# A change to a kernel

A Trainium2 kernel in Tile. Each change is traced through the code before it is run; then its result is given, and at the end why.

## The inputs

From the reference program:

~~~python
D_MODEL = 1024
BATCH = 1
SEQ = 512
DEPTH = 1
DEC_BATCH = 1
DEC_SEQ = 32
PAST_LEN = 1024
CHUNK = 64
Q_BLOCK = 128
DIFF_HEADS = 4
HEAD_DIM = 64
DIFF_WIDTH = DIFF_HEADS * 2 * HEAD_DIM
GMLP_GROUPS = 4
GMLP_CHUNK = 128
GMLP_GROUP_DIM = 128
GMLP_WIDTH = GMLP_GROUPS * GMLP_GROUP_DIM
MIX_WIDTH = DIFF_WIDTH + GMLP_WIDTH
IN_COLS = 3 * DIFF_WIDTH + 2 * GMLP_WIDTH
D_FF = 2816
N_MEM = 256
MEM_HEADS = 4
MEM_HEAD_DIM = D_MODEL // MEM_HEADS
LN_EPS = 1e-5
ALPHA = (2 * DEPTH) ** 0.25
BETA = (8 * DEPTH) ** -0.25
kernel_name = "hybrid_diffattn_gmlp_macaron_deepnorm_stream_step"
F32 = jnp.float32
_first_inputs = setup_inputs
_narrow_inputs = setup_inputs
~~~

The reference program's inputs, by name, type and shape:

~~~text
x_prompt: float32 [1, 512, 1024]
x_sample: float32 [1, 32, 1024]
cache_k: float32 [1, 1, 1024, 4, 2, 64]
cache_v: float32 [1, 1, 1024, 4, 128]
cache_mem_k: float32 [1, 1, 256, 4, 256]
cache_mem_v: float32 [1, 1, 256, 4, 256]
mem_prompt: float32 [1, 256, 1024]
ffn1_w_gu: float32 [1, 1024, 5632]
ffn1_w_down: float32 [1, 2816, 1024]
ln1_g: float32 [1, 1024]
ln1_b: float32 [1, 1024]
w_in: float32 [1, 1024, 2560]
lambda_q1: float32 [1, 64]
lambda_k1: float32 [1, 64]
lambda_q2: float32 [1, 64]
lambda_k2: float32 [1, 64]
subln_g: float32 [1, 128]
gmlp_ln_g: float32 [1, 512]
gmlp_ln_b: float32 [1, 512]
gmlp_ws: float32 [1, 4, 128, 128]
gmlp_bs: float32 [1, 4, 128]
w_out: float32 [1, 1024, 1024]
ln2_g: float32 [1, 1024]
ln2_b: float32 [1, 1024]
cross_wq: float32 [1, 1024, 1024]
cross_wk: float32 [1, 1024, 1024]
cross_wv: float32 [1, 1024, 1024]
cross_wo: float32 [1, 1024, 1024]
ln3_g: float32 [1, 1024]
ln3_b: float32 [1, 1024]
ffn2_w_gu: float32 [1, 1024, 5632]
ffn2_w_down: float32 [1, 2816, 1024]
ln4_g: float32 [1, 1024]
ln4_b: float32 [1, 1024]
~~~

## The kernel

This version passes the check below. Parts that the changes do not touch are left out, as marked.

~~~python
import math
from contextlib import ExitStack
import concourse.bass as bass
import concourse.tile as tile
from concourse import mybir
from concourse.masks import make_identity
from concourse._compat import with_exitstack
F32 = mybir.dt.float32
F32R = mybir.dt.float32r
I32 = mybir.dt.int32
AF = mybir.ActivationFunctionType
ALU = mybir.AluOpType
AX = mybir.AxisListType
P = 128
D_MODEL = 1024
NK = 8
NP_TOK = 512
NS_TOK = 32
T = NP_TOK + NS_TOK
HALF = 272
HALVES = ((0, HALF), (HALF, T))
TOK_TILES = ((0, 128), (128, 128), (256, 128), (384, 128), (512, 32))
PIECES = ((0, 6), (6, 14), (14, 22))
HEADS = 4
HD = 64
PAST = 1024
NMEM = 256
ALPHA = 2.0 ** 0.25
LAM_INIT = 0.2
EPS = 1e-5
SLOPES = [2.0 ** (-2 * (h + 1)) for h in range(HEADS)]
CH = 1024
def stream_order():
    order = []
    def ffn(tag):
        for lo, hi in PIECES:
            for m in range(lo, hi):
                order.append((tag + "g", m))
                order.append((tag + "u", m))
# ... lines 40 to 49 stand in the diff
    order.extend(("wv", i) for i in range(8))
    order.extend(("wk", m) for m in range(NK))
    order.extend(("wq", m) for m in range(NK))
    order.extend(("cmk", i) for i in range(2))
    order.extend(("cmv", i) for i in range(2))
    order.extend(("wo", m) for m in range(NK))
    ffn("ffn2")
    return order
def stream_size(e):
    return (e[2] - e[1]) * P if e[0].endswith("d") else CH
@with_exitstack
def layer_kernel(ctx, tc, d):
    nc = tc.nc
    V, S, G, PE, DMA = nc.vector, nc.scalar, nc.gpsimd, nc.tensor, nc.sync
    cnt = [0]
    def nm(s):
        cnt[0] += 1
        return f"{s}_{cnt[0]}"
    gp = ctx.enter_context(tc.tile_pool(name="gp", bufs=1))
    wp = ctx.enter_context(tc.tile_pool(name="wp", bufs=1))
    acc_pool = ctx.enter_context(tc.tile_pool(name="accp", bufs=2, space=bass.MemoryType.PSUM))
    aux_pool = ctx.enter_context(tc.tile_pool(name="auxp", bufs=4, space=bass.MemoryType.PSUM))
    def acc():
        return acc_pool.tile([P, 2, 512], F32, tag="acc", name=nm("acc"))
    def aux():
        return aux_pool.tile([P, 512], F32, tag="aux", name=nm("aux"))
    def t1(dt=F32):
        return gp.tile([P, HALF], dt, tag="t1", name=nm("t1"), bufs=10)
    def tiny(w=8, dt=F32):
        return gp.tile([P, w], dt, tag="tiny", name=nm("tiny"), bufs=24)
    order = stream_order()
# ... lines 81 to 97 left out
    def emit_split(upto):
        while state["split"] < min(upto, len(order)):
# ... lines 100 to 105 left out
            else:
                hi = wp.tile([P, CH], F32R, tag="whi", name=nm("whi"), bufs=4)
                lo = wp.tile([P, CH], F32R, tag="wlo", name=nm("wlo"), bufs=4)
# ... lines 109 to 114 left out
    def chunks(key, n=1, ahead=1):
        i = state["next"]
        assert order[i][0] == key, (order[i], key)
        state["next"] = i + n
        emit_raw(i + n + 2)
        emit_split(i + n + ahead)
        return [split.pop(j) for j in range(i, i + n)]
    def mm3(ps, cols, wh, wl, xh, xl, first, last):
        for p_, (a, b) in zip(ps, cols):
            PE.matmul(p_, lhsT=wh, rhs=xh[:, a:b], start=first, stop=False)
        for p_, (a, b) in zip(ps, cols):
            PE.matmul(p_, lhsT=wh, rhs=xl[:, a:b], start=False, stop=False)
        for p_, (a, b) in zip(ps, cols):
            PE.matmul(p_, lhsT=wl, rhs=xh[:, a:b], start=False, stop=last)
    def proj(ps, cols, ch, xh, xl, nk):
        wh, wl = ch
        for k in range(nk):
            ks = slice(k * P, (k + 1) * P)
            mm3(ps, cols, wh[:, ks], wl[:, ks], xh[k], xl[k], k == 0, k == nk - 1)
    def const(shape, dt=F32, name=None):
        return gp.tile(shape, dt, name=nm(name or "const"))
    lnp = const([P, 64], name="lnp")
    XH = [gp.tile([P, T], F32R, name=nm("xh")) for _ in range(NK)]
    XL = [gp.tile([P, T], F32R, name=nm("xl")) for _ in range(NK)]
    D = [gp.tile([P, T], F32, name=nm("res")) for _ in range(NK)]
    emit_raw(1)
    for k in range(NK):
        DMA.dma_start(out=D[k], in_=d["xT"][k])
        if k == 0:
            emit_raw(2)
    DMA.dma_start(out=lnp, in_=d["lnp"])
    for k in range(NK):
        S.activation(XH[k], D[k], AF.Copy)
# ... lines 148 to 155 stand in the diff
    G.memset(ones128, 1.0 / 128.0)
    c1024 = const([P, 1], name="c1024")
    G.memset(c1024, 1.0 / 1024.0)
    def rsqrt_cols(v, n, w=P):
        nv, y, t = tiny(), tiny(8, I32), tiny()
        V.tensor_scalar(out=nv[:w, :n], in0=v[:w, :n], scalar1=-0.5, scalar2=None, op0=ALU.mult)
        V.tensor_scalar(
            out=y[:w, :n], in0=v[:w, :n].bitcast(I32), scalar1=-0.5, scalar2=1597463007.0,
            op0=ALU.mult, op1=ALU.add,
        )
        yf = y[:w, :n].bitcast(F32)
        for _ in range(3):
            V.tensor_tensor(out=t[:w, :n], in0=yf, in1=nv[:w, :n], op=ALU.mult)
            V.tensor_tensor(out=t[:w, :n], in0=t[:w, :n], in1=yf, op=ALU.mult)
            y2 = tiny()
            V.scalar_tensor_tensor(
                out=y2[:w, :n], in0=t[:w, :n], scalar=1.5, in1=yf, op0=ALU.add, op1=ALU.mult
            )
            yf = y2[:w, :n]
        return yf
    class PostNorm:
# ... lines 177 to 183 stand in the diff
            dm = D[m][:, a:b]
            V.scalar_tensor_tensor(out=dm, in0=dm, scalar=self.alpha, in1=ps, op0=ALU.mult, op1=ALU.add)
            if m == 0:
                sp = aux()
                PE.matmul(sp[:, :n], lhsT=ones128, rhs=dm, start=True, stop=True)
                self.shift[hf] = sp
            V.tensor_tensor(out=dm, in0=dm, in1=self.shift[hf][:, :n], op=ALU.subtract)
            sq = t1()
# ... lines 192 to 224 stand in the diff
                out=v[:, :nt], in0=q, scalar=EPS, in1=mm[:, :nt], op0=ALU.add, op1=ALU.subtract
            )
            r = rsqrt_cols(v, nt)
            nb = tiny()
            V.scalar_tensor_tensor(
                out=nb[:, :nt], in0=mu, scalar=-1.0, in1=r, op0=ALU.mult, op1=ALU.mult
            )
            out = []
            for col in (r, nb):
                dg = t1()
# ... lines 235 to 241 stand in the diff
                PE.matmul(bp[:, :n], lhsT=ones, rhs=dg, start=True, stop=True)
                out.append(bp)
            R = out[0]
            B = t1()
            S.activation(B, out[1][:, :n], AF.Copy)
            for m in range(NK):
                dm = D[m][:, a:b]
                gi = self.idx * 16 + m
                gc, bc = lnp[:, gi : gi + 1], lnp[:, gi + 8 : gi + 9]
                V.tensor_tensor(out=dm, in0=dm, in1=R[:, :n], op=ALU.mult)
# ... lines 252 to 276 left out
    def both(ch, xh, xl, nk):
        ps = acc()
        proj([ps[:, 0, :HALF], ps[:, 1, :HALF]], HALVES, ch, xh, xl, nk)
        return ps[:, :, :HALF]
    def first_four(keys, xh, xl):
        chs, pss = [], []
        for hf in range(2):
            for j in range(4):
                if hf == 0:
                    chs.append(chunks(keys[j])[0])
                if j % 2 == 0:
                    pss.append(acc())
                proj([pss[-1][:, j % 2, :HALF]], [HALVES[hf]], chs[j], xh, xl, NK)
                yield j, hf, pss[-1][:, j % 2, :HALF]
    def v3(t_):
        return t_.rearrange("p (h n) -> p h n", n=HALF)
    def ffn(tag, ln, split_start):
        with tc.tile_pool(name=nm("ffn"), bufs=1) as fp:
            H_bufs = 16
            def gate_up(hh, hl, pg, pu):
                n = hh.shape[1]
                sg, ht = (fp.tile([P, T], F32, tag="ft", name=nm("ft"), bufs=6) for _ in range(2))
                sv, hv = (t_[:, :n].rearrange("p (h n) -> p h n", n=HALF) for t_ in (sg, ht))
# ... lines 300 to 303 left out
            for pi, (lo, hi) in enumerate(PIECES):
                hhs, hls = [], []
                for m in range(lo, hi):
                    hhs.append(fp.tile([P, T], F32R, tag="H", name=nm("H"), bufs=H_bufs))
                    hls.append(fp.tile([P, T], F32R, tag="H", name=nm("H"), bufs=H_bufs))
# ... lines 309 to 324 left out
                nk = hi - lo
                if pi < len(PIECES) - 1:
                    for m in range(NK):
                        ps = both(chunks(tag + "d")[0], hhs, hls, nk)
                        V.scalar_tensor_tensor(
                            out=v3(D[m]), in0=v3(D[m]), scalar=ALPHA if pi == 0 else 1.0, in1=ps,
                            op0=ALU.mult, op1=ALU.add,
                        )
                else:
                    proj_into_norm(tag + "d", hhs, hls, nk, ln)
# ... lines 335 to 343 stand in the diff
        def neg_abs(dst, w, pats):
            ti = t2(I32)
            for p0, p1, b_ in pats:
                G.iota(ti[p0:p1, :w], pattern=[[-1, w]], base=b_, channel_multiplier=1)
            V.tensor_copy(dst, ti[:, :w])
            V.scalar_tensor_tensor(out=dst, in0=dst, scalar=-1.0, in1=dst, op0=ALU.mult, op1=ALU.min)
        neg_abs(base, 512, [(0, P, 384)])
        G.memset(base[0:64, 448:512], -1e30)
        for c, w in enumerate((512, 512, NS_TOK)):
            neg_abs(base_s[c], w, [(32 * j, 32 * j + 32, PAST - 512 * c) for j in range(4)])
        lam4 = t1()[:, : 4 * HD]
        DMA.dma_start(out=lam4, in_=d["lam"].partition_broadcast(P))
# ... lines 356 to 366 left out
        V.tensor_tensor(out=nlam, in0=le[:, 1:2], in1=le[:, 0:1], op=ALU.subtract)
        V.tensor_scalar(out=nlam, in0=nlam, scalar1=-LAM_INIT, scalar2=None, op0=ALU.add)
        gcol = mp.tile([P, 1], F32, name="gcol")
        DMA.dma_start(out=gcol, in_=d["subln"])
        V.tensor_scalar(out=gcol, in0=gcol, scalar1=1.0 - LAM_INIT, scalar2=None, op0=ALU.mult)
        cvec = mp.tile([P, 1], F32, name="cvec")
        slope_s = []
        G.memset(cvec, 1.0)
        for j in (1, 3):
            G.tensor_copy(cvec[32 * j : 32 * j + 32], nlam[32 * j : 32 * j + 32])
        for pr in range(2):
            s_ = mp.tile([P, 1], F32, name=f"slope_s{pr}")
# ... lines 379 to 385 stand in the diff
        )
        grow = mp.tile([P, 512], F32, name="grow")
        brow = mp.tile([P, 512], F32, name="brow")
        bsr = mp.tile([P, 4, P], F32, name="bsr")
        DMA.dma_start(out=grow, in_=d["glng"].partition_broadcast(P))
        DMA.dma_start(out=brow, in_=d["glnb"].partition_broadcast(P))
        DMA.dma_start(out=bsr, in_=d["gbs"].partition_broadcast(P))
        wst = t2()
        DMA.dma_start(out=wst, in_=d["gws"])
# ... lines 395 to 399 left out
        wsh = mp.tile([P, 4, P], F32R, name="wsh")
        wsl = mp.tile([P, 4, P], F32R, name="wsl")
        wsf = wst.rearrange("p (g t) -> p g t", g=4)
        S.activation(wsh, wsf, AF.Copy)
        V.tensor_tensor(out=wsl, in0=wsf, in1=wsh.bitcast(F32), op=ALU.subtract)
        O = [mp.tile([P, T], F32, name=nm("o")) for _ in range(HEADS)]
        M = mp.tile([P, 4, T], F32, name="M")
        GT = mp.tile([P, 5, 512], F32, name="GT")
# ... lines 408 to 414 stand in the diff
        def q_out(h, qk, ps, cs):
            qs = 0.125 / SLOPES[h]
            qh, ql = qk[0], qk[1]
            S.activation(v3(qh[:, cs]), ps, AF.Copy, scale=qs)
            V.scalar_tensor_tensor(
                out=v3(ql[:, cs]), in0=ps, scalar=qs, in1=v3(qh[:, cs]).bitcast(F32),
                op0=ALU.mult, op1=ALU.subtract,
            )
        def q_done(h, qk):
            hp = h % 2
            for m in range(2):
                rows = slice(64 * m, 64 * m + 64)
                c = 64 * hp + 32 * m
                for src, dst in zip(qk[:2], QS):
                    G.tensor_copy(dst[rows, hp, c : c + 32], src[rows, NP_TOK:T])
        def split_out(f, hi, lo, ps, cs):
            S.activation(v3(f[:, cs]), ps, AF.Copy)
            V.tensor_copy(hi[:, cs], f[:, cs])
            G.tensor_tensor(out=lo[:, cs], in0=f[:, cs], in1=hi[:, cs].bitcast(F32), op=ALU.subtract)
        def k_done(h, qk, kf):
            DMA.dma_start(out=d["kT"][h], in_=kf)
            kn = [mp.tile([P, NS_TOK], F32R, name=nm("kn"), tag="kn", bufs=4) for _ in range(2)]
# ... lines 437 to 473 stand in the diff
                bst = tiny()
                V.bn_stats(out=bst[:w, :6], in_=GT[:w, tt])
                V.bn_aggr(out=mv[:w, 2 * tt : 2 * tt + 2], in_=bst[:w, :6])
            G.memset(v, 1.0)
            mvv = mv[:, :10].rearrange("p (t s) -> p t s", s=2)
            V.tensor_scalar(out=v[:, :4], in0=mvv[:, :4, 1], scalar1=EPS, scalar2=None, op0=ALU.add)
            V.tensor_scalar(out=v[:NS_TOK, 4:5], in0=mv[:NS_TOK, 9:10], scalar1=EPS, scalar2=None, op0=ALU.add)
            r = rsqrt_cols(v, 5)
            for tt, (a, w) in enumerate(TOK_TILES):
                ge = GT[:w, tt]
# ... lines 484 to 491 left out
                vh, vl = t2(F32R), t2(F32R)
                S.activation(vh[:w], ge, AF.Copy)
                V.tensor_tensor(out=vl[:w], in0=ge, in1=vh[:w].bitcast(F32), op=ALU.subtract)
                pm = aux()
                pmv = pm.rearrange("p (g t) -> p g t", g=4)
                for g in range(4):
                    gs = slice(g * P, (g + 1) * P)
                    PE.matmul(pmv[:, g, :w], lhsT=vh[:w, gs], rhs=wsh[:w, g, :w], start=True, stop=False)
                    PE.matmul(pmv[:, g, :w], lhsT=vh[:w, gs], rhs=wsl[:w, g, :w], start=False, stop=False)
                    PE.matmul(pmv[:, g, :w], lhsT=vl[:w, gs], rhs=wsh[:w, g, :w], start=False, stop=True)
                V.tensor_tensor(out=M[:, :, a : a + w], in0=pmv[:, :, :w], in1=bsr[:, :, :w], op=ALU.add)
        ALL = slice(0, T)
        def head_proj(h):
# ... lines 505 to 526 stand in the diff
                    [mp.tile([P, 2, 256], F32R, tag="aT", name=nm("aT"), bufs=6) for _ in range(hf + 1)]
                    for _ in range(2)
                ]
                for i in (2 * hf, 2 * hf + 1):
                    n = P * (i + 1)
                    sc = [aux(), aux()]
                    for m in range(2):
                        rows = slice(64 * m, 64 * m + 64)
                        qc = slice(i * P, i * P + P)
# ... lines 536 to 539 left out
                    nmx, sm, rc = tiny(), tiny(), tiny()
# ... lines 541 to 545 left out
                    for m in range(2):
                        S.activation(
                            e[m][:, :n], e[m][:, :n], AF.Exp, bias=nmx[:, m : m + 1], scale=-1.0,
                            accum_out=sm[:, m : m + 1],
                        )
                    V.reciprocal(out=rc[:, :2], in_=sm[:, :2])
                    V.tensor_tensor(out=rc[:, 2:3], in0=rc[:, 1:2], in1=nlam, op=ALU.mult)
                    V.tensor_scalar(
                        out=e[0][:, :n], in0=e[0][:, :n], scalar1=rc[:, 0:1], scalar2=None, op0=ALU.mult
                    )
                    V.scalar_tensor_tensor(
# ... lines 557 to 587 stand in the diff
        SW = (512, 512, NS_TOK)
        def sample_scores(pr):
            ck = chunks("ck", 2)
            E = [t2(), t2(), t1()]
            mx = tiny()
            for c, n in enumerate(SW):
                sp = aux()
                for hp in range(2):
# ... lines 596 to 609 left out
            nmx, sm, rc = tiny(), tiny(), tiny()
            V.tensor_reduce(out=nmx[:, :1], in_=mx[:, :3], axis=AX.X, op=ALU.min)
            for c, n in enumerate(SW):
                S.activation(
                    E[c][:, :n], E[c][:, :n], AF.Exp, bias=nmx[:, :1], scale=-1.0, accum_out=sm[:, c : c + 1]
                )
            V.tensor_reduce(out=sm[:, 3:4], in_=sm[:, :3], axis=AX.X, op=ALU.add)
            V.reciprocal(out=rc[:, :1], in_=sm[:, 3:4])
# ... lines 618 to 637 stand in the diff
                S.activation(h_, p_[:w, :n], AF.Copy)
                V.tensor_tensor(out=l_, in0=p_[:w, :n], in1=h_.bitcast(F32), op=ALU.subtract)
# ... lines 640 to 675 stand in the diff
                bp = aux()
                PE.matmul(bp[:, : b - a], lhsT=ones, rhs=dg[:, a:b], start=True, stop=True)
                V.scalar_tensor_tensor(
                    out=O[h][:, a:b], in0=O[h][:, a:b], scalar=gcol, in1=bp[:, : b - a],
                    op0=ALU.mult, op1=ALU.mult,
                )
        def u_proj(g):
# ... lines 683 to 715 stand in the diff
        st1 = sample_scores(1)
        gating()
        u_proj(0)
        u_proj(1)
        sample_pv(1, st1)
        for h in range(2, 4):
            sub_norm(h)
        u_proj(2)
        u_proj(3)
        for k in range(NK):
            src = O[k] if k < 4 else M[:, k - 4]
# ... lines 727 to 729 left out
    with tc.tile_pool(name="cross", bufs=1) as cp:
        def t3(dt=F32):
            return cp.tile([P, 512], dt, tag="t3", name=nm("t3"), bufs=8)
        def ptile():
            return cp.tile([P, 512], F32R, tag="pt", name=nm("pt"), bufs=10)
        def qt():
            return cp.tile([P, T], F32R, tag="cq", name=nm("cq"), bufs=16)
        MTH, MTL = [], []
        mk_mem = chunks("mem", 2)
        for i in range(2):
            raw = mk_mem[i][0]
            for j in range(2):
                a, b = qt(), qt()
                src = raw[:, j * 512 : (j + 1) * 512]
# ... lines 744 to 750 left out
        for c in range(2):
            chs = chunks("wv", 4)
            cs = slice(c * 512, (c + 1) * 512)
            for mt in range(2):
                ps = acc()[:, 0]
                for k in range(NK):
                    wh, wl = (t_[:, (k % 2) * 512 : (k % 2) * 512 + 512] for t_ in chs[k // 2])
                    xh, xl = (t_[k][:, mt * P : (mt + 1) * P] for t_ in (MTH, MTL))
# ... lines 759 to 777 left out
        for t_ in QC:
            G.memset(t_.bitcast(F32), 0.0)
        q = {}
        def q_proj(m):
            qh, ql = qt(), qt()
            ps = both(chunks("wq")[0], XH, XL, NK)
            S.activation(v3(qh), ps, AF.Copy, scale=0.0625)
            V.scalar_tensor_tensor(
                out=v3(ql), in0=ps, scalar=0.0625, in1=v3(qh).bitcast(F32), op0=ALU.mult, op1=ALU.subtract
            )
            h = m // 2
# ... lines 789 to 827 stand in the diff
            for b in range(2):
                a = (2 * hf + b) * P
                for dt_ in range(2):
                    kk = 2 * h + dt_
                    for j, (q_, k_) in enumerate(((0, MKH), (0, MKL), (1, MKH))):
                        PE.matmul(
# ... lines 834 to 841 stand in the diff
            for et in range(2):
                c = h * 256 + et * P
                for mt in range(2):
                    for j, (v_, p_) in enumerate(((MVH, pth), (MVH, ptl), (MVL, pth))):
                        PE.matmul(
                            po[:, et * 256 : (et + 1) * 256], lhsT=v_[mt][:, c : c + P],
                            rhs=p_[:, mt * 256 : (mt + 1) * 256],
                            start=mt == 0 and j == 0, stop=mt == 1 and j == 2,
                        )
            for et in range(2):
                kk = 2 * h + et
                src = po[:, et * 256 : (et + 1) * 256]
                cs = slice(256 * hf, 256 * hf + 256)
                S.activation(XH[kk][:, cs], src, AF.Copy)
                V.tensor_tensor(out=XL[kk][:, cs], in0=src, in1=XH[kk][:, cs].bitcast(F32), op=ALU.subtract)
        def sample_cross_scores():
            cmk = chunks("cmk", 2)
            ps = aux()
            for kk in range(NK):
                ms = slice((kk % 4) * NMEM, (kk % 4 + 1) * NMEM)
                for j, (q_, k_) in enumerate(((0, 0), (0, 1), (1, 0))):
                    PE.matmul(
# ... lines 864 to 871 stand in the diff
            po = aux()
            for kk in range(NK):
                h = kk // 2
                for mt in range(2):
                    for j, (v_, p_) in enumerate(((0, pth), (0, ptl), (1, pth))):
                        PE.matmul(
                            po[:, kk * NS_TOK : (kk + 1) * NS_TOK], lhsT=cmv[mt][v_][:, kk * P : (kk + 1) * P],
                            rhs=p_[:, mt * P + h * NS_TOK : mt * P + (h + 1) * NS_TOK],
                            start=mt == 0 and j == 0, stop=mt == 1 and j == 2,
                        )
            for kk in range(NK):
                src = po[:, kk * NS_TOK : (kk + 1) * NS_TOK]
# ... lines 884 to 889 left out
        for hf in range(2):
# ... lines 891 to 893 left out
        for hf in range(2):
# ... lines 895 to 897 left out
        for hf in range(2):
            cross_values(0, hf)
            cross_scores(2, hf)
        for hf in range(2):
# ... lines 902 to 910 left out
def pack(inputs):
    import numpy as np
    def a(name):
        return np.asarray(inputs[name])
    x = np.concatenate([a("x_prompt")[0], a("x_sample")[0]], 0)
    xT = np.ascontiguousarray(x.T).reshape(NK, P, T)
    def mtile(w, c0):
        k = w.shape[0] // P
# ... lines 919 to 924 stand in the diff
    sq = {"wout": a("w_out")[0], "wk": a("cross_wk")[0], "wq": a("cross_wq")[0], "wo": a("cross_wo")[0]}
    wv = a("cross_wv")[0]
    dff = dn["ffn1"].shape[0]
    ckT = a("cache_k")[0, 0].transpose(1, 2, 3, 0).reshape(HEADS, P, PAST)
    cv = a("cache_v")[0, 0]
    cmkT = a("cache_mem_k")[0, 0].reshape(NMEM, D_MODEL).T.reshape(NK, P, NMEM)
    cmv = a("cache_mem_v")[0, 0].reshape(NMEM, D_MODEL)
    memT = a("mem_prompt")[0].T.reshape(NK, P, NMEM)
    def block(e):
        k = e[0]
        if k.startswith("ffn"):
            f, s = k[:4], k[4]
# ... lines 937 to 944 stand in the diff
            return ktile(wv, 512 * (e[1] // 4), e[1] % 4)
# ... lines 946 to 952 stand in the diff
            return cmkT[4 * e[1] : 4 * e[1] + 4].transpose(1, 0, 2).reshape(P, CH)
        if k == "cmv":
            return cmv[e[1] * P : (e[1] + 1) * P]
        raise KeyError(k)
    ws = np.concatenate([np.ascontiguousarray(block(e)).reshape(-1) for e in stream_order()])
    cols = [a(f"ln{i}_{s}")[0].reshape(NK, P).T for i in (1, 2, 3, 4) for s in "gb"]
    return {
        "xT": xT,
        "ws": ws,
        "lnp": np.ascontiguousarray(np.concatenate(cols, 1)),
        "lam": np.concatenate([a(n)[0] for n in ("lambda_q1", "lambda_k1", "lambda_q2", "lambda_k2")]),
        "subln": np.ascontiguousarray(a("subln_g")[0].reshape(P, 1)),
        "glng": np.ascontiguousarray(a("gmlp_ln_g")[0]),
        "glnb": np.ascontiguousarray(a("gmlp_ln_b")[0]),
        "gbs": np.ascontiguousarray(a("gmlp_bs")[0]),
        "gws": np.ascontiguousarray(a("gmlp_ws")[0].transpose(2, 0, 1).reshape(P, 4 * P)),
    }
# ... lines 970 to 976 stand in the diff
}
def kernel(**inputs):
    import numpy as np
    import concourse.bacc as bacc
    from concourse.bass_utils import run_bass_kernel_spmd as run
    nc = bacc.Bacc("TRN2", target_bir_lowering=False, num_devices=1, dynamic_dma_scratch_size=1024)
# ... lines 983 to 985 left out
        d[name] = nc.dram_tensor(f"in_{name}", arr.shape, mybir.dt.from_np(arr.dtype), kind="ExternalInput").ap()
    for name, shape in OUTS.items():
        d[name] = nc.dram_tensor(f"out_{name}", shape, F32, kind="ExternalOutput").ap()
    with tile.TileContext(nc) as tc:
        layer_kernel(tc, d)
    r = run(nc, [arrays], core_ids=[0])
# ... lines 992 to 998 stand in the diff
        y[:n].reshape(1, n, D_MODEL),
        y[n:].reshape(1, NS_TOK, D_MODEL),
        k[:n].reshape(1, 1, n, HEADS, 2, HD),
        v[:n].reshape(1, 1, n, HEADS, 2 * HD),
        mk.reshape(1, 1, NMEM, HEADS, 256),
        got["mv"].reshape(1, 1, NMEM, HEADS, 256),
        k[n:].reshape(1, 1, NS_TOK, HEADS, 2, HD),
        v[n:].reshape(1, 1, NS_TOK, HEADS, 2 * HD),
        got["vn"].reshape(1, 1, NS_TOK, HEADS, P),
    )
~~~

## The check

Each version is built for the chip and then run in the instruction-level simulator with its race detector on. The run must end, and the outputs must be finite and agree with the reference within bounds. A version can fail by a data race, a semaphore race, a deadlock, NaN or inf, wrong values, a read of memory that it has not written, or a refusal by the build. The simulator fills memory that was never written with NaN and refuses most reads of bytes that still belong to an earlier tile. Tile gives a tile its slot at its first write; tiles of one tag take their slots in the order in which the code first writes them, while other ready work may be reordered; a deadlock over slots is found when the kernel is built.

## Change 1, to the kernel above

~~~diff
--- before.py
+++ after.py
@@ -40,10 +40,10 @@
             for m in range(NK):
                 order.append((tag + "d", lo, hi, m))
     ffn("ffn1")
-    order.extend((("q", 0), ("k", 0), ("v", 0), ("q", 1)))
-    order.extend((("k", 1), ("v", 1), ("gv", 0), ("ck", 0), ("ck", 1)))
-    order.extend((("q", 2), ("k", 2), ("v", 2), ("gv", 1), ("cv", 0), ("cv", 1)))
-    order.extend((("q", 3), ("k", 3), ("v", 3), ("gv", 2), ("gv", 3), ("ck", 2), ("ck", 3)))
+    order.extend((("q", 0), ("k", 0), ("v", 0), ("v", 1)))
+    order.extend((("q", 1), ("k", 1), ("gv", 0), ("gv", 1), ("ck", 0), ("ck", 1)))
+    order.extend((("q", 2), ("k", 2), ("v", 2), ("v", 3), ("cv", 0), ("cv", 1)))
+    order.extend((("q", 3), ("k", 3), ("gv", 2), ("gv", 3), ("ck", 2), ("ck", 3)))
     order.extend((("u", 0), ("u", 1), ("cv", 2), ("cv", 3), ("u", 2), ("u", 3)))
     order.extend(("wout", m) for m in range(NK))
     order.extend(("mem", i) for i in range(2))
@@ -148,8 +148,6 @@
         V.tensor_tensor(out=XL[k], in0=D[k], in1=XH[k].bitcast(F32), op=ALU.subtract)
     identF = const([P, P], name="identF")
     make_identity(nc, identF)
-    identR = const([P, P], F32R, name="identR")
-    G.tensor_copy(identR, identF)
     ones = const([P, P], name="ones")
     G.memset(ones, 1.0)
     ones128 = const([P, P], name="ones128")
@@ -177,7 +175,7 @@
         def __init__(self, idx, alpha=1.0, last=False):
             self.idx, self.alpha, self.last = idx, alpha, last
             self.shift, self.s, self.q = {}, {}, {}
-            self.prev, self.tail = {}, {}
+            self.prev = {}
         def add(self, m, hf, ps):
             a, b = HALVES[hf]
             n = b - a
@@ -192,33 +190,33 @@
             S.activation(sq, dm, AF.Square)
             if m == 0:
                 self.prev[hf] = (dm, sq)
-            elif m == NK - 1:
-                self.tail[hf] = (dm, sq)
             else:
                 if m == 1:
                     self.s[hf], self.q[hf] = t1(), t1()
                     s0, q0 = self.prev.pop(hf)
                 else:
                     s0, q0 = self.s[hf], self.q[hf]
-                G.tensor_tensor(out=self.s[hf], in0=s0, in1=dm, op=ALU.add)
+                eng = V if m == NK - 1 else G
+                eng.tensor_tensor(out=self.s[hf], in0=s0, in1=dm, op=ALU.add)
                 G.tensor_tensor(out=self.q[hf], in0=q0, in1=sq, op=ALU.add)
         def finish(self, hf):
             a, b = HALVES[hf]
             n = b - a
-            starts = (0, 128, HALF - 128)
             nt = 3
             widths = (128, 128, HALF - 256)
             st = aux()
-            for o_, parts in ((0, (self.s[hf], self.tail[hf][0])), (nt, (self.q[hf], self.tail[hf][1]))):
-                for j, c in enumerate(starts):
-                    for i, t_ in enumerate(parts):
-                        PE.matmul(
-                            st[:, o_ + j : o_ + j + 1], lhsT=t_[:, c : c + P], rhs=c1024,
-                            start=i == 0, stop=i == 1,
-                        )
+            for i, t_ in enumerate((self.s[hf], self.q[hf])):
+                for j, w in enumerate(widths):
+                    PE.matmul(
+                        st[:w, 2 * j + i : 2 * j + i + 1], lhsT=t_[:, j * P : j * P + w], rhs=c1024,
+                        start=True, stop=True,
+                    )
             mq = tiny()
-            V.tensor_copy(mq[:, : 2 * nt], st[:, : 2 * nt])
-            mu, q = mq[:, :nt], mq[:, nt : 2 * nt]
+            G.memset(mq, 1.0)
+            V.tensor_copy(mq[:, :4], st[:, :4])
+            V.tensor_copy(mq[: widths[2], 4:6], st[: widths[2], 4:6])
+            mqv = mq[:, :6].rearrange("p (t s) -> p t s", s=2)
+            mu, q = mqv[:, :, 0], mqv[:, :, 1]
             mm, v = tiny(), tiny()
             V.tensor_tensor(out=mm[:, :nt], in0=mu, in1=mu, op=ALU.mult)
             V.scalar_tensor_tensor(
@@ -235,7 +233,7 @@
                 for j in range(nt):
                     w = widths[j]
                     V.tensor_scalar(
-                        out=dg[:, j * P : j * P + w], in0=identF[:, P - w :],
+                        out=dg[:, j * P : j * P + w], in0=identF[:, :w],
                         scalar1=col[:, j : j + 1], scalar2=None, op0=ALU.mult,
                     )
                 bp = aux()
@@ -335,9 +333,9 @@
     ffn("ffn1", PostNorm(0), False)
     with tc.tile_pool(name="mid", bufs=1) as mp:
         def t2(dt=F32):
-            return mp.tile([P, 512], dt, tag="t2", name=nm("t2"), bufs=8)
+            return mp.tile([P, 512], dt, tag="t2", name=nm("t2"), bufs=7)
         def tp(dt=F32):
-            return mp.tile([P, T], dt, tag="tp", name=nm("tp"), bufs=4)
+            return mp.tile([P, T], dt, tag="tp", name=nm("tp"), bufs=3)
         base = mp.tile([P, 512], F32, name="base")
         base_s = [mp.tile([P, 512], F32, name="base_s0"), mp.tile([P, 512], F32, name="base_s1"),
                   mp.tile([P, NS_TOK], F32, name="base_s2")]
@@ -379,7 +377,7 @@
             for j in range(2):
                 G.memset(s_[64 * j : 64 * j + 64], -SLOPES[2 * pr + j])
             slope_s.append(s_)
-        comb = mp.tile([P, 64], F32R, name="comb")
+        comb = mp.tile([P, 64], F32, name="comb")
         idv = identF.rearrange("p (h m q) -> p h m q", h=2, m=2)
         V.tensor_tensor(
             out=comb.rearrange("p (h q) -> p h q", h=2), in0=idv[:, :, 0], in1=idv[:, :, 1], op=ALU.add
@@ -408,7 +406,6 @@
         QS = [mp.tile([P, 2, P], F32R, name=nm("qs")) for _ in range(2)]
         for t_ in QS:
             G.memset(t_.bitcast(F32), 0.0)
-        SV = [[mp.tile([NS_TOK, P], F32R, name=nm("sv")) for _ in range(2)] for _ in range(HEADS)]
         KN, VT = {}, {}
         def qk_tiles():
             return [mp.tile([P, T], F32R, tag="qk", name=nm("qk"), bufs=8) for _ in range(4)]
@@ -437,37 +434,37 @@
             for t_, s_ in zip(kn, qk[2:]):
                 G.tensor_copy(t_, s_[:, NP_TOK:T])
             KN[h] = kn
-        def v_done(h, vf, vh, vl):
-            DMA.dma_start(out=d["vT"][h], in_=vf)
-            vt = [mp.tile([P, 4, P], F32R, tag="vt", name=nm("vt"), bufs=4) for _ in range(2)]
-            pn = aux()
-            for i, (src, dst) in enumerate(zip((vh, vl), vt)):
-                pt = aux()
-                for tt in range(4):
-                    ts = slice(tt * P, (tt + 1) * P)
-                    PE.matmul(pt[:, ts], lhsT=src[:, ts], rhs=identR, start=True, stop=True)
-                PE.matmul(pn[:NS_TOK, i * P : (i + 1) * P], lhsT=src[:, NP_TOK:T], rhs=identR, start=True, stop=True)
-                ptv = pt.rearrange("p (t e) -> p t e", t=4)
-                if i == 0:
-                    S.activation(dst, ptv, AF.Copy)
-                    S.activation(SV[h][0], pn[:NS_TOK, :P], AF.Copy)
-                else:
-                    V.tensor_copy(dst, ptv)
-                    V.tensor_copy(SV[h][1], pn[:NS_TOK, P : 2 * P])
-            VT[h] = vt
-        def gv_out(f, hi, lo, ps, cs):
-            S.activation(v3(f[:, cs]), ps, AF.Gelu_apprx_tanh)
-            V.tensor_copy(hi[:, cs], f[:, cs])
-            G.tensor_tensor(out=lo[:, cs], in0=f[:, cs], in1=hi[:, cs].bitcast(F32), op=ALU.subtract)
-        def gv_done(m, hi, lo):
-            pt, pn = aux(), aux()
+        def tok_major(ch, ps, tt):
+            a, w = TOK_TILES[tt]
+            for k in range(NK):
+                wh, wl = (c[:, (k % 4) * 256 : (k % 4) * 256 + 256] for c in ch[k // 4])
+                xh, xl = XH[k][:, a : a + w], XL[k][:, a : a + w]
+                PE.matmul(ps[:w], lhsT=xh, rhs=wh, start=k == 0, stop=False)
+                PE.matmul(ps[:w], lhsT=xh, rhs=wl, start=False, stop=False)
+                PE.matmul(ps[:w], lhsT=xl, rhs=wh, start=False, stop=k == NK - 1)
+        def v_tiles(pr, ch, tts):
+            vt = VT.setdefault(pr, [])
+            for n_, tt in enumerate(tts):
+                a, w = TOK_TILES[tt]
+                if n_ % 2 == 0:
+                    ps2 = acc()
+                ps = ps2[:, n_ % 2, :256]
+                tok_major(ch, ps, tt)
+                vf = t1()[:w, :256]
+                vh, vl = (mp.tile([P, 256], F32R, tag="vt", name=nm("vt"), bufs=14) for _ in range(2))
+                S.activation(vf, ps[:w], AF.Copy)
+                DMA.dma_start(out=d["v"][a : a + w, pr * 256 : (pr + 1) * 256], in_=vf)
+                V.tensor_copy(vh[:w], vf)
+                G.tensor_tensor(out=vl[:w], in0=vf, in1=vh[:w].bitcast(F32), op=ALU.subtract)
+                vt.append((vh, vl))
+        def gv_tiles(c):
+            ch = chunks("gv", 2)
             for tt, (a, w) in enumerate(TOK_TILES):
-                dst = pt[:, a : a + P] if tt < 4 else pn[:NS_TOK, :P]
-                PE.matmul(dst, lhsT=hi[:, a : a + w], rhs=identR, start=True, stop=False)
-                PE.matmul(dst, lhsT=lo[:, a : a + w], rhs=identR, start=False, stop=True)
-            ms = slice(m * P, (m + 1) * P)
-            V.tensor_copy(GT[:, :4, ms], pt.rearrange("p (t e) -> p t e", t=4))
-            V.tensor_copy(GT[:NS_TOK, 4, ms], pn[:NS_TOK, :P])
+                if tt % 2 == 0:
+                    ps2 = acc()
+                ps = ps2[:, tt % 2, :256]
+                tok_major(ch, ps, tt)
+                S.activation(GT[:w, tt, c * 256 : (c + 1) * 256], ps[:w], AF.Gelu_apprx_tanh)
         def gating():
             mv, v = tiny(16), tiny()
             for tt, (a, w) in enumerate(TOK_TILES):
@@ -505,22 +502,14 @@
             qk = qk_tiles()
             q_out(h, qk, both(chunks("q")[0], XH, XL, NK), ALL)
             q_done(h, qk)
-            kv_proj(h, qk)
-            return qk
-        def kv_proj(h, qk):
             kf = tp()
             split_out(kf, qk[2], qk[3], both(chunks("k")[0], XH, XL, NK), ALL)
             k_done(h, qk, kf)
-            vf, vh, vl = tp(), tp(F32R), tp(F32R)
-            split_out(vf, vh, vl, both(chunks("v")[0], XH, XL, NK), ALL)
-            v_done(h, vf, vh, vl)
-        def gv_proj(m):
-            f, hi, lo = tp(), tp(F32R), tp(F32R)
-            gv_out(f, hi, lo, both(chunks("gv")[0], XH, XL, NK), ALL)
-            gv_done(m, hi, lo)
+            return qk
         def attention(h, qh, ql, kh, kl):
             sl = SLOPES[h]
-            vt = VT[h]
+            vt = VT[h // 2]
+            hs = slice((h % 2) * P, (h % 2 + 1) * P)
             for hf in range(2):
                 nkt = 2 * hf + 2
                 aT = [
@@ -557,31 +546,23 @@
                         out=e[0][:, :n], in0=e[1][:, :n], scalar=rc[:, 2:3], in1=e[0][:, :n],
                         op0=ALU.mult, op1=ALU.add,
                     )
-                    ah, al = t2(F32R), t2(F32R)
-                    S.activation(ah[:, :n], e[0][:, :n], AF.Copy)
-                    V.tensor_tensor(
-                        out=al[:, :n], in0=e[0][:, :n], in1=ah[:, :n].bitcast(F32), op=ALU.subtract
-                    )
                     qo = (i % 2) * P
-                    for src, dst, eng in ((ah, aT[0], S), (al, aT[1], V)):
-                        pt = aux()
-                        for kt in range(i + 1):
-                            ks = slice(kt * P, (kt + 1) * P)
-                            PE.matmul(pt[:, ks], lhsT=src[:, ks], rhs=identR, start=True, stop=True)
-                        for u, dt_ in enumerate(dst):
-                            w = min(2, i + 1 - 2 * u)
-                            o_ = dt_[:, :w, qo : qo + P]
-                            i_ = pt[:, u * 256 : u * 256 + w * P].rearrange("p (k q) -> p k q", q=P)
-                            if eng is S:
-                                S.activation(o_, i_, AF.Copy)
-                            else:
-                                V.tensor_copy(o_, i_)
+                    pt = aux()
+                    for kt in range(i + 1):
+                        ks = slice(kt * P, (kt + 1) * P)
+                        PE.matmul(pt[:, ks], lhsT=e[0][:, ks], rhs=identF, start=True, stop=True)
+                    for u in range(hf + 1):
+                        w = min(2, i + 1 - 2 * u)
+                        th, tl = (aT[j][u][:, :w, qo : qo + P] for j in range(2))
+                        p_ = pt[:, u * 256 : u * 256 + w * P].rearrange("p (k q) -> p k q", q=P)
+                        S.activation(th, p_, AF.Copy)
+                        V.tensor_tensor(out=tl, in0=p_, in1=th.bitcast(F32), op=ALU.subtract)
                 po = aux()
                 for kt in range(nkt):
                     c0 = P if kt == nkt - 1 else 0
                     for j, (v_, a_) in enumerate(((0, 0), (0, 1), (1, 0))):
                         PE.matmul(
-                            po[:, c0:256], lhsT=vt[v_][:, kt], rhs=aT[a_][kt // 2][:, kt % 2, c0:256],
+                            po[:, c0:256], lhsT=vt[kt][v_][:, hs], rhs=aT[a_][kt // 2][:, kt % 2, c0:256],
                             start=kt == 0 and j == 0, stop=kt == nkt - 1 and j == 2,
                         )
                 V.tensor_copy(O[h][:, 256 * hf : 256 * hf + 256], po[:, :256])
@@ -618,20 +599,14 @@
             V.tensor_tensor(out=rc[:, 1:2], in0=rc[:, :1], in1=cvec, op=ALU.mult)
             pt, pn = aux(), aux()
             for c, n in enumerate(SW):
-                eh, el = (t2(F32R), t2(F32R)) if c < 2 else (t1(F32R), t1(F32R))
-                S.activation(eh[:, :n], E[c][:, :n], AF.Copy, scale=rc[:, 1:2])
-                V.scalar_tensor_tensor(
-                    out=el[:, :n], in0=E[c][:, :n], scalar=rc[:, 1:2], in1=eh[:, :n].bitcast(F32),
-                    op0=ALU.mult, op1=ALU.subtract,
+                V.tensor_scalar(
+                    out=E[c][:, :n], in0=E[c][:, :n], scalar1=rc[:, 1:2], scalar2=None, op0=ALU.mult
                 )
-                for kt in range(max(1, n // P)):
-                    w = min(n, P)
+                w = min(n, P)
+                for kt in range(n // w):
                     k0 = (4 * c + kt) * 64
                     dst = pt[:, k0 : k0 + 64] if c < 2 else pn[:NS_TOK, :64]
-                    for j, e_ in enumerate((eh, el)):
-                        PE.matmul(
-                            dst, lhsT=e_[:, kt * P : kt * P + w], rhs=comb, start=j == 0, stop=j == 1
-                        )
+                    PE.matmul(dst, lhsT=E[c][:, kt * P : kt * P + w], rhs=comb, start=True, stop=True)
             tT = [(t2(F32R), t1(F32R)) for _ in range(2)]
             for i_, p_, n, w in ((0, pt, 512, P), (1, pn, 64, NS_TOK)):
                 h_, l_ = tT[0][i_][:w, :n], tT[1][i_][:w, :n]
@@ -640,36 +615,42 @@
             return tT
         def sample_pv(pr, tT):
             cv = chunks("cv", 2)
-            po = aux()
+            po = aux()[:64, :256]
+            for kt in range(9):
+                for j, (v_, a_) in enumerate(((0, 0), (0, 1), (1, 0))):
+                    if kt < 8:
+                        lt = tT[a_][0][:, kt * 64 : (kt + 1) * 64]
+                        rt = cv[kt // 4][v_][:, (kt % 4) * 256 : (kt % 4 + 1) * 256]
+                    else:
+                        lt = tT[a_][1][:NS_TOK, :64]
+                        rt = VT[pr][4][v_][:NS_TOK]
+                    PE.matmul(po, lhsT=lt, rhs=rt, start=kt == 0 and j == 0, stop=kt == 8 and j == 2)
+            ob = t1()
+            S.activation(ob[:64, :256], po, AF.Copy)
+            pq = aux()
             for hp in range(2):
-                h = 2 * pr + hp
-                dst = po[:, hp * NS_TOK : (hp + 1) * NS_TOK]
-                for kt in range(9):
-                    for j, (v_, a_) in enumerate(((0, 0), (0, 1), (1, 0))):
-                        c = hp * NS_TOK
-                        if kt < 8:
-                            lt = cv[hp][v_][:, kt * P : (kt + 1) * P]
-                            rt = tT[a_][0][:, kt * 64 + c : kt * 64 + c + NS_TOK]
-                        else:
-                            lt = SV[h][v_]
-                            rt = tT[a_][1][:NS_TOK, c : c + NS_TOK]
-                        PE.matmul(dst, lhsT=lt, rhs=rt, start=kt == 0 and j == 0, stop=kt == 8 and j == 2)
+                r_ = slice(hp * NS_TOK, (hp + 1) * NS_TOK)
+                PE.matmul(
+                    pq[:, r_], lhsT=ob[r_, hp * P : (hp + 1) * P], rhs=identF[r_, r_], start=True, stop=True
+                )
             for hp in range(2):
-                V.tensor_copy(O[2 * pr + hp][:, NP_TOK:T], po[:, hp * NS_TOK : (hp + 1) * NS_TOK])
+                V.tensor_copy(O[2 * pr + hp][:, NP_TOK:T], pq[:, hp * NS_TOK : (hp + 1) * NS_TOK])
         def sub_norm(h):
             sq = tp()
             S.activation(sq, O[h], AF.Square)
             st = aux()
-            for j, c in enumerate((0, 128, 256, 384, 416)):
-                PE.matmul(st[:, j : j + 1], lhsT=sq[:, c : c + P], rhs=ones128[:, :1], start=True, stop=True)
+            for j, (c, w) in enumerate(TOK_TILES):
+                PE.matmul(st[:w, j : j + 1], lhsT=sq[:, c : c + w], rhs=ones128[:, :1], start=True, stop=True)
             v = tiny()
-            V.tensor_scalar(out=v[:, :5], in0=st[:, :5], scalar1=EPS, scalar2=None, op0=ALU.add)
+            G.memset(v, 1.0)
+            V.tensor_scalar(out=v[:, :4], in0=st[:, :4], scalar1=EPS, scalar2=None, op0=ALU.add)
+            V.tensor_scalar(out=v[:NS_TOK, 4:5], in0=st[:NS_TOK, 4:5], scalar1=EPS, scalar2=None, op0=ALU.add)
             r = rsqrt_cols(v, 5)
             dg = tp()
             for j in range(5):
                 w = P if j < 4 else NS_TOK
                 V.tensor_scalar(
-                    out=dg[:, j * P : j * P + w], in0=identF[:, P - w :], scalar1=r[:, j : j + 1],
+                    out=dg[:, j * P : j * P + w], in0=identF[:, :w], scalar1=r[:, j : j + 1],
                     scalar2=None, op0=ALU.mult,
                 )
             for a, b in HALVES:
@@ -683,33 +664,33 @@
             u = tp()
             S.activation(v3(u), both(chunks("u")[0], XH, XL, NK), AF.Gelu_apprx_tanh)
             G.tensor_tensor(out=M[:, g], in0=M[:, g], in1=u, op=ALU.mult)
-        QK = {0: qk_tiles(), 1: qk_tiles()}
-        kf, vf, vh, vl = tp(), tp(), tp(F32R), tp(F32R)
-        for j, hf, ps in first_four(["q", "k", "v", "q"], XH, XL):
-            ps = ps.rearrange("p (h n) -> p h n", h=1)
+        QK = {0: qk_tiles()}
+        kf = tp()
+        cq, ck_ = chunks("q")[0], chunks("k")[0]
+        cv_ = None
+        for hf in range(2):
             cs = slice(*HALVES[hf])
-            if j % 3 == 0:
-                q_out(j // 3, QK[j // 3], ps, cs)
-            elif j == 1:
-                split_out(kf, QK[0][2], QK[0][3], ps, cs)
-            else:
-                split_out(vf, vh, vl, ps, cs)
+            ps = acc()
+            for j, ch in enumerate((cq, ck_)):
+                proj([ps[:, j, :HALF]], [HALVES[hf]], ch, XH, XL, NK)
+            q_out(0, QK[0], ps[:, 0:1, :HALF], cs)
+            split_out(kf, QK[0][2], QK[0][3], ps[:, 1:2, :HALF], cs)
+            if hf == 0:
+                cv_ = chunks("v", 2)
+            v_tiles(0, cv_, (0, 1) if hf == 0 else (2, 3, 4))
         q_done(0, QK[0])
         k_done(0, QK[0], kf)
-        v_done(0, vf, vh, vl)
-        q_done(1, QK[1])
         attention(0, *QK[0])
-        kv_proj(1, QK[1])
-        gv_proj(0)
+        QK[1] = head_proj(1)
+        gv_tiles(0)
         attention(1, *QK[1])
         st0 = sample_scores(0)
         QK[2] = head_proj(2)
-        gv_proj(1)
+        v_tiles(1, chunks("v", 2), range(5))
+        sample_pv(0, st0)
         attention(2, *QK[2])
-        sample_pv(0, st0)
         QK[3] = head_proj(3)
-        gv_proj(2)
-        gv_proj(3)
+        gv_tiles(1)
         for h in range(2):
             sub_norm(h)
         attention(3, *QK[3])
@@ -789,39 +770,30 @@
             for src, dst in zip((qh, ql), QC):
                 G.tensor_copy(dst[:, m, 32 * h : 32 * h + 32], src[:, NP_TOK:T])
             q[m] = (qh, ql)
-        def softmax_split(ps, n_maps):
-            pv = ps[:, : n_maps * NMEM].rearrange("p (b m) -> p b m", m=NMEM)
+        def softmax_T(ps, n_maps):
+            n = n_maps * NMEM
+            pv = ps[:, :n].rearrange("p (b m) -> p b m", m=NMEM)
             mx, sm, rc = tiny(), tiny(), tiny()
             V.tensor_reduce(out=mx[:, :n_maps], in_=pv, axis=AX.X, op=ALU.max, negate=True)
-            e, ph, pl = t3(), t3(F32R), t3(F32R)
+            e = t3()
             for b in range(n_maps):
                 bs = slice(b * NMEM, (b + 1) * NMEM)
                 S.activation(
                     e[:, bs], ps[:, bs], AF.Exp, bias=mx[:, b : b + 1], scale=1.0, accum_out=sm[:, b : b + 1]
                 )
             V.reciprocal(out=rc[:, :n_maps], in_=sm[:, :n_maps])
+            pt = aux()
             for b in range(n_maps):
                 bs = slice(b * NMEM, (b + 1) * NMEM)
-                S.activation(ph[:, bs], e[:, bs], AF.Copy, scale=rc[:, b : b + 1])
-                V.scalar_tensor_tensor(
-                    out=pl[:, bs], in0=e[:, bs], scalar=rc[:, b : b + 1], in1=ph[:, bs].bitcast(F32),
-                    op0=ALU.mult, op1=ALU.subtract,
-                )
-            return ph, pl
-        def transposed(src, n_maps, eng):
-            pt = aux()
-            for b in range(n_maps):
+                V.tensor_scalar(out=e[:, bs], in0=e[:, bs], scalar1=rc[:, b : b + 1], scalar2=None, op0=ALU.mult)
                 for mt in range(2):
                     o_ = (mt * n_maps + b) * P
                     s_ = (b * 2 + mt) * P
-                    PE.matmul(pt[:, o_ : o_ + P], lhsT=src[:, s_ : s_ + P], rhs=identR, start=True, stop=True)
-            dst = ptile()
-            n = 2 * n_maps * P
-            if eng is S:
-                S.activation(dst[:, :n], pt[:, :n], AF.Copy)
-            else:
-                V.tensor_copy(dst[:, :n], pt[:, :n])
-            return dst
+                    PE.matmul(pt[:, o_ : o_ + P], lhsT=e[:, s_ : s_ + P], rhs=identF, start=True, stop=True)
+            th, tl = ptile(), ptile()
+            S.activation(th[:, :n], pt[:, :n], AF.Copy)
+            V.tensor_tensor(out=tl[:, :n], in0=pt[:, :n], in1=th[:, :n].bitcast(F32), op=ALU.subtract)
+            return th, tl
         PT = {}
         def cross_scores(h, hf):
             ps = aux()
@@ -834,8 +806,7 @@
                             ps[:, b * NMEM : (b + 1) * NMEM], lhsT=q[kk][q_][:, a : a + P], rhs=k_[:, kk],
                             start=dt_ == 0 and j == 0, stop=dt_ == 1 and j == 2,
                         )
-            ph, pl = softmax_split(ps, 2)
-            PT[h, hf] = transposed(ph, 2, S), transposed(pl, 2, V)
+            PT[h, hf] = softmax_T(ps, 2)
         def cross_values(h, hf):
             pth, ptl = PT.pop((h, hf))
             po = aux()
@@ -864,8 +835,7 @@
                         ps[:, :NMEM], lhsT=QC[q_][:, kk], rhs=cmk[kk // 4][k_][:, ms],
                         start=kk == 0 and j == 0, stop=kk == NK - 1 and j == 2,
                     )
-            ph, pl = softmax_split(ps, 1)
-            PT["s"] = transposed(ph, 1, S), transposed(pl, 1, V)
+            PT["s"] = softmax_T(ps, 1)
         def sample_cross_values():
             pth, ptl = PT.pop("s")
             cmv = chunks("cmv", 2)
@@ -919,6 +889,8 @@
         return w[:, c0 : c0 + P].reshape(k, P, P).transpose(1, 0, 2).reshape(P, k * P)
     def ktile(w, c0, i):
         return w[2 * i * P : 2 * (i + 1) * P, c0 : c0 + 512].reshape(2, P, 512).transpose(1, 0, 2).reshape(P, CH)
+    def rows4(w, i):
+        return w[4 * i * P : 4 * (i + 1) * P].reshape(4, P, 256).transpose(1, 0, 2).reshape(P, CH)
     w_in = a("w_in")[0]
     gu = {"ffn1": a("ffn1_w_gu")[0], "ffn2": a("ffn2_w_gu")[0]}
     dn = {"ffn1": a("ffn1_w_down")[0], "ffn2": a("ffn2_w_down")[0]}
@@ -937,8 +909,11 @@
             if s == "d":
                 return mtile(dn[f][e[1] * P : e[2] * P], e[3] * P)
             return mtile(gu[f], e[1] * P + (dff if s == "u" else 0))
-        if k in ("q", "k", "v", "u", "gv"):
-            return mtile(w_in, {"q": 0, "k": 512, "v": 1024, "u": 1536, "gv": 2048}[k] + e[1] * P)
+        if k in ("q", "k", "u"):
+            return mtile(w_in, {"q": 0, "k": 512, "u": 1536}[k] + e[1] * P)
+        if k in ("v", "gv"):
+            c0 = (1024 if k == "v" else 2048) + 256 * (e[1] // 2)
+            return rows4(w_in[:, c0 : c0 + 256], e[1] % 2)
         if k in sq:
             return mtile(sq[k], e[1] * P)
         if k == "wv":
@@ -946,7 +921,7 @@
         if k == "ck":
             return ckT[e[1]]
         if k == "cv":
-            return cv[:, e[1]].reshape(8, P, P).transpose(1, 0, 2).reshape(P, CH)
+            return rows4(cv[:, 2 * (e[1] // 2) : 2 * (e[1] // 2) + 2].reshape(PAST, 256), e[1] % 2)
         if k == "mem":
             return memT[4 * e[1] : 4 * e[1] + 4].transpose(1, 0, 2).reshape(P, CH)
         if k == "cmk":
@@ -970,7 +945,7 @@
 OUTS = {
     "yT": (NK, P, T),
     "kT": (HEADS, P, T),
-    "vT": (HEADS, P, T),
+    "v": (T, 512),
     "vn": (NS_TOK, 512),
     "mkT": (NK, P, NMEM),
     "mv": (NMEM, D_MODEL),
@@ -992,7 +967,7 @@
     got = {name: np.asarray(r.results[0][f"out_{name}"]) for name in OUTS}
     y = np.ascontiguousarray(got["yT"].reshape(D_MODEL, T).T)
     k = np.ascontiguousarray(got["kT"].reshape(512, T).T)
-    v = np.ascontiguousarray(got["vT"].reshape(512, T).T)
+    v = got["v"]
     mk = np.ascontiguousarray(got["mkT"].reshape(D_MODEL, NMEM).T)
     n = NP_TOK
     return (
~~~

### Trace

1. Hunks in order.
- Stream order: v, gv taken in pairs.
- `identR` removed.
- PostNorm: `tail` removed, m = 7 summed in; `finish` uses widths 128, 128, 16, `st` columns 2j+i, `identF[:, :w]`.
- t2 bufs 7, tp bufs 3; `comb` F32; `SV` removed.
- `tok_major`, `v_tiles`, `gv_tiles`: acc tiles, tag vt [128,256] bufs 14, DMA to `d["v"]`.
- `head_proj` without v.
- `attention`: fp32 transpose, then S and V read `pt`; `vt[kt][v_][:, hs]`.
- Sample path: fp32 matmul with `comb`; `sample_pv` into `po[:64,:256]`, then `pq`.
- `sub_norm` by TOK_TILES.
- Main sequence reordered.
- `softmax_T`.
- pack: `rows4`, output `v`.

2. Does consumption match the stream order? Calls: q0, k0, v×2; q1, k1; gv×2; ck×2; q2, k2; v×2; cv×2 (`sample_pv(0)`); q3, k3; gv×2; ck×2; u0, u1; cv×2; u2, u3. This equals the list entry for entry, so the assert in `chunks` holds.

3. Do the four whi/wlo slots deadlock in the opening loop? Number q0=a, k0=a+1, v0=a+2, v1=a+3, q1=a+4. `chunks("v", 2)` runs `emit_split(i + n + ahead)` with bound a+5, so q1 is split, a fifth live chunk with `bufs=4`. Its write needs the release of q0, whose last reader is the hf = 1 `proj`. That projection needs an acc slot. acc tiles in order: A (q,k hf 0), B (v tiles 0,1), C (q,k hf 1), two slots. C takes A's slot once `q_out` and `split_out` have read A; those are written before the q1 split and need only qk and tp slots. C's matmuls need q0, k0, XH, XL, all present. So C runs, q0 is released, the q1 split proceeds. B needs v0, v1, which hold slots 3 and 4. B's evacuation on S is traced after the split, but other ready work may be reordered, and C does not depend on B's evacuation. No cycle forms. The engines of the split stand in lines left out.

4. Does tag vt, 14 slots, suffice? Pair 0 takes 5×2 = 10. Tiles 0–3 (8 slots) are last read in `attention(1)`; tile 4 (2 slots) in `sample_pv(0)`. Pair 1 needs 10 while 2 stay live: 12 ≤ 14. `attention(1)` precedes `v_tiles(1)` and needs nothing from it. Closed by the count.

5. tp with 3 slots: `kf` ends at its DMA; `sub_norm` holds `sq`, then `dg`; `u` one. At most three overlap, none waits on later work. t2 with 7: `base_s` setup temporaries die early; `sample_scores` holds E0, E1 and two tT; tT survive to `sample_pv(0)`, with no attention in between; st1 holds two across `gating`, which needs vh, vl: 4 of 7. The allocation of `e` is left out; `ah`, `al` are gone, so pressure fell.

6. qk tag, 8 slots: QK0 four, QK1 four, QK2 after `attention(0)`. kn bufs 4: KN0, KN1 are read in `sample_scores(0)`, before `head_proj(2)`. Both fit.

7. `tok_major`: `rows4` chunk i holds rows 512i..512i+511 as [P, 4×256]; k = 5 reads `ch[1]` columns 256:512, rows 640..767, matching `XH[5]`. Output `ps2[:, n_%2, :256]`, one group per bank. tt = 4: lhsT [128,32], out `ps[:32]`; every reader uses `[:w]`. `d["v"]` rows 0..543 by columns 0:256, 256:512 are all written. GT columns 0:256 and 256:512 are written before `gating`, rows `[:w]` as it reads them.

8. PostNorm `finish`: six single matmuls with `start=True, stop=True` in one bank; the Trainium skill, "PSUM — Partial Sum Buffer", says a first matmul clears bits and leaves data, so earlier columns survive. Columns 4, 5 are written on rows 0..15 and read only there; `G.memset(mq, 1.0)` fills the rest. For those rows v = 1 + EPS − 1 ≈ 1e-5, r ≈ 316, finite; the identity's zeros remove it, since `identF[:, :16]` is nonzero only on rows 0..15. Column order: 2j is mean, 2j+1 is q; `mqv[:, :, 0]` picks 0, 2, 4. `sub_norm` follows the same scheme with `G.memset(v, 1.0)`. The sum chain m = 1..7 now includes m = 7.

9. `attention`, i = 0: hf = 0, u = 0, w = 1, `pt[:, 0:128]`. i = 1: w = 2. i = 2: u = 0 w = 2, u = 1 w = 1, `pt[:, 256:384]`, written by kt = 2. i = 3: both w = 2. The PV loop's last kt uses `c0 = P`, skipping the unwritten block. V's subtract has one PSUM input and waits on `th`; Tile orders S and V on the bank. `vt[kt][v_][:, hs]` is [128 keys, 128 e]. Scores are multiplied by `identF` in fp32, both operands F32; `comb` F32 pairs with F32 `E`.

10. `sample_pv` values: lhsT tT [keys, 64], rhs cv [keys, 256]; `rows4` of heads 2pr, 2pr+1, chunk kt//4, block kt%4 gives keys 128kt onward. kt = 8 uses `VT[pr][4][v_][:32]`. `po` row hp·32+q, column hp·128+e is the wanted block; `ob[r_, hp*P:...]` selects it. Values agree.

11. The two `pq` matmuls. hp = 0: lhsT `ob[0:32, 0:128]`, rhs `identF[0:32, 0:32]`, out `pq[:, 0:32]`. hp = 1: lhsT `ob[32:64, 128:256]`, rhs `identF[32:64, 32:64]`, out `pq[:, 32:64]`. The Trainium skill, "TensorE: Matmul & The Clock Gate", says the row tile follows the operands' start partition and that K = 32 matmuls in distinct row groups run concurrently. These are row tiles 0 and 32, K = 32 both. Both write `pq = aux()`, one bank, all 128 partitions, so the same quadrants. They are neighbours on PE: both depend only on `S.activation(ob...)` and nothing stands between them. Does anything order them? The columns are disjoint, so no data dependency exists; Tile gives two TensorE instructions queue order only, which does not keep different row tiles apart. The PSUM page of the Trainium skill states that two TensorE writes from different row tiles of one tiling mode into one bank × quadrant collide, with the error at four or more columns; here 32. The earlier code used K = 32 only from partition 0, and attention's `rows` halves write separate tiles `sc = [aux(), aux()]`. No line closes this: a PSUM bank conflict at `sample_pv(0)`.

12. `softmax_T`: n_maps = 2 writes blocks 0, 2, 1, 3 of `pt`, index (mt·2+b)·128, matching `p_[:, mt*256...]`; n_maps = 1 writes 0:256 and reads `[:n]` = 256. `e` is scaled before its transposes. Clean.

13. Space: vt grows from 4×2 KiB to 14×1 KiB (+6 KiB); t2 −2 KiB, tp −2176 B, `SV` −4 KiB, `identR` −512 B. Net shrink.

14. Weighing. Indices, first writes and slot counts close in steps 2–10, 12, 13; the slot cycle of step 3 is the weaker risk and has an escape. The conflict in step 11 stands on every schedule, at the first `sample_pv`. The forecast is a PSUM bank conflict between the two `pq` matmuls, reported as a data race.

Verdict before the run: it fails with a data race (chance of passing: 17 in 100).

### Result

The version failed with a data race.

~~~text
PsumBankConflict: PSUM bank conflict (core 0): PE WRITE(aux_676_5600) and the earlier PE WRITE(aux_676_5600) both use PSUM bank 7, partitions 0-31, and nothing orders them: the earlier instruction is PE instruction #3997 and engine PE is only synchronized with PE instructions through #3992. PSUM collision: two Tensor Engine matmuls from different row tiles (stationary operands at SBUF partitions 0 and 32, tiling mode 32x128) write the same PSUM bank quadrant (partitions 0-127 and 0-127) without ordering. The PE array runs different row tiles of one tiling mode concurrently; on trn2 this is NRT error 1004 (PSUM_COLLISION) at 4 or more fp32 columns per matmul and silently wrong sums at 1-2 columns.
Prior Instruction I-5601 :  PE Matmult wait:S[Activation_49]>=240 out=[dt.float32@aux_676_5600_set:[[512, 128], [1, 32]]] in=[dt.float32@identF_28_121_set:[[128, 32], [1, 32]], dt.float32@t1_675_5598_set:[[272, 32], [1, 128]]] start_tensor_calc=True stop_tensor_calc=True tile_size=(32, 128) tile_position=(0, 0) 
Current Instruction I-5602 :  PE Matmult out=[dt.float32@aux_676_5600_set+32:[[512, 128], [1, 32]]] in=[dt.float32@identF_28_121_set+4128:[[128, 32], [1, 32]], dt.float32@t1_675_5598_set+8832:[[272, 32], [1, 128]]] start_tensor_calc=True stop_tensor_calc=True tile_size=(32, 128) tile_position=(32, 0)  update:S[PE_49]+=6
~~~

## Trying a fix

Step 11 found this fault: I-5601 and I-5602 are the hp = 0 and hp = 1 matmuls of `sample_pv` into `pq` (aux_676_5600), reading `ob` (t1_675_5598) at row tiles (0, 0) and (32, 0). The repair must put both on one row tile; this also keeps `pq` in one slot.

~~~diff
--- before.py
+++ after.py
@@ -632,5 +632,5 @@
                 r_ = slice(hp * NS_TOK, (hp + 1) * NS_TOK)
                 PE.matmul(
-                    pq[:, r_], lhsT=ob[r_, hp * P : (hp + 1) * P], rhs=identF[r_, r_], start=True, stop=True
+                    pq[:, r_], lhsT=ob[:64, hp * P : (hp + 1) * P], rhs=identF[:64, r_], start=True, stop=True
                 )
             for hp in range(2):
~~~

Both matmuls now contract over partitions 0 to 63 from start partition 0, so they share a row tile and queue order suffices. Column q of `identF[:64, r_]` is one only at row 32·hp + q, so each picks the same 32 rows; the other head's rows are written, finite and multiplied by zero. No tile or slot is added. The remaining risk is a later fault that this stop hid, in the gating, normalisation or cross part; steps 8 and 12 find none. Chance of passing: 89 in 100.

The patched version passed the check.

The run confirms that with both `pq` matmuls on one row tile no conflict is left and the outputs agree with the reference; the patched version was not run on a chip. The patch cures the fault and keeps the rest of the change. One row tile was not the only repair, as the word "must" in the fix text suggests: a separate PSUM tile for each of the two matmuls would also keep them apart. The printed code shows no other place to mend.

## Why change 1 failed

The Trainium skill, "PSUM — Partial Sum Buffer", gives the rule that decides the case: two TensorE writes from different row tiles of one tiling mode into one bank and quadrant collide, even at disjoint columns. Before the change `sample_pv` was protected because its matmul operands, `SV[h]` included, all started at partition 0. A chip would be harmed: that page gives error 1004 from 4 columns per matmul, and these write 32.

The trace in hindsight. Step 11 decided it and holds: it foresaw the two matmuls, their row tiles and the shared bank. Step 3 (the split engines), step 5 (the allocation of `e`), step 6 (the reads of `KN` in `sample_scores`) and step 11's remark on the earlier code's K = 32 matmuls and attention's score tiles rested in part on left-out lines. The first run got past the build, where a slot deadlock is found, so the slot doubts of steps 3–6 and the space sum of step 13 are settled. The patched version differs from the failing one only in the operands of the `pq` matmuls, so its pass bears out the checks of steps 7–10 and 12 in the simulator.

To carry over. When a change slices matmul operands at different start partitions with K below 128, check whether those matmuls write one PSUM bank and quadrant. Disjoint columns and PE queue order do not separate row tiles. Give each row tile its own PSUM tile, start all the operands at the same partition, or otherwise keep the writes in different banks or quadrants or order them by a wait.
